# A change to a kernel

A Trainium2 kernel in raw Bass. Each change is traced through the code before it is run; then its result is given, and at the end why.

## The inputs

From the reference program:

~~~python
D_MODEL = 1024
BATCH = 1
SEQ = 512
DEPTH = 1
D_MIX = D_MODEL
D_ATT = D_MIX // 2
D_HYENA = D_MIX - D_ATT
DIFF_HEAD_DIM = 64
V_HEAD_DIM = 2 * DIFF_HEAD_DIM
N_DIFF_HEADS = D_ATT // V_HEAD_DIM
N_HYENA_GROUPS = 8
HYENA_GROUP_DIM = D_HYENA // N_HYENA_GROUPS
D_IN = 3 * D_ATT + 3 * D_HYENA
HYENA_SHORT_CONV = 3
HYENA_EMB_DIM = 33
HYENA_FILTER_ORDER = 64
HYENA_DECAY_TARGET = 1e-2
HYENA_FAST_DECAY = 0.3
HYENA_SLOW_DECAY = 1.5
D_FF = 2816
REL_BUCKETS = 32
REL_MAX_DIST = 128
Q_BLOCK = 128
RMS_EPS = 1e-6
kernel_name = "hymba_diffattn_hyena_macaron_encoder"
F32 = jnp.float32
_drawn_inputs = setup_inputs
def setup_inputs(seed: int = 0) -> dict:
    key = jax.random.key(seed)
    ks = iter(jax.random.split(key, 48))
    def nrm(shape, scale):
        return jax.random.normal(next(ks), shape, F32) * scale
    def gain(shape):
        return 1.0 + nrm(shape, 0.02)
    D, L, FO, E = D_MODEL, DEPTH, HYENA_FILTER_ORDER, HYENA_EMB_DIM
    return {
        "x": nrm((BATCH, SEQ, D), 1.0),
        "rel_bias": nrm((REL_BUCKETS, N_DIFF_HEADS), 0.2),
        "ffn1_norm": gain((L, D)),
        "ffn1_w_gate": nrm((L, D, D_FF), D ** -0.5),
        "ffn1_w_up": nrm((L, D, D_FF), D ** -0.5),
        "ffn1_w_down": nrm((L, D_FF, D), D_FF ** -0.5),
        "mix_norm": gain((L, D)),
        "w_in": nrm((L, D, D_IN), D ** -0.5),
        "lambda_q1": nrm((L, DIFF_HEAD_DIM), 0.1),
        "lambda_k1": nrm((L, DIFF_HEAD_DIM), 0.1),
        "lambda_q2": nrm((L, DIFF_HEAD_DIM), 0.1),
        "lambda_k2": nrm((L, DIFF_HEAD_DIM), 0.1),
        "diff_subln": gain((L, V_HEAD_DIM)),
        "hy_conv_w": nrm((L, HYENA_SHORT_CONV, 3 * D_HYENA), HYENA_SHORT_CONV ** -0.5),
        "hy_conv_b": nrm((L, 3 * D_HYENA), 0.02),
        "hy_f_w1": nrm((L, E, FO), E ** -0.5),
        "hy_f_b1": nrm((L, FO), 0.02),
        "hy_f_w2": nrm((L, FO, FO), FO ** -0.5),
        "hy_f_b2": nrm((L, FO), 0.02),
        "hy_f_w3": nrm((L, FO, FO), FO ** -0.5),
        "hy_f_b3": nrm((L, FO), 0.02),
        "hy_f_w4": nrm((L, FO, 2 * D_HYENA), FO ** -0.5),
        "hy_f_freq": gain((L, FO)),
        "hy_bias": nrm((L, D_HYENA), 1.0),
        "hy_out_norm": gain((L, D_HYENA)),
        "w_out": nrm((L, D_MIX, D), D_MIX ** -0.5),
        "ffn2_norm": gain((L, D)),
        "ffn2_w_gate": nrm((L, D, D_FF), D ** -0.5),
        "ffn2_w_up": nrm((L, D, D_FF), D ** -0.5),
        "ffn2_w_down": nrm((L, D_FF, D), D_FF ** -0.5),
        "final_norm": gain((D,)),
    }
def setup_inputs(seed=0):
    import zlib
    import numpy as np
    out = dict(_drawn_inputs(seed))
    spreads = {}
    factors = {'ffn1_norm': 4.617,
     'lambda_k1': 8.0,
     'lambda_q2': 8.0,
     'diff_subln': 7.276,
     'hy_conv_b': 2.856,
     'hy_f_b1': 3.487,
     'hy_f_b2': 3.319,
     'hy_f_b3': 2.706,
     'hy_f_freq': 5.004,
     'hy_out_norm': 5.692,
     'ffn2_norm': 8.0,
     'final_norm': 2.777}
    for name, (base, spread) in spreads.items():
        noise = np.random.default_rng([zlib.crc32(name.encode()), seed]).standard_normal(out[name].shape)
        drawn = base * np.exp(spread * noise) if base else spread * noise
        out[name] = __import__('jax').numpy.asarray(drawn.astype(out[name].dtype))
    for name, factor in factors.items():
        out[name] = (out[name] * factor).astype(out[name].dtype)
    return out
~~~

## The kernel

This version passes the check below. Parts that the changes do not touch are left out, as marked.

~~~python
from contextlib import ExitStack
import math
import numpy as np
import concourse.bass as bass
from concourse import mybir
F32 = mybir.dt.float32
F32R = mybir.dt.float32r
ALU = mybir.AluOpType
ACT = mybir.ActivationFunctionType
AX = mybir.AxisListType
P = 128
D = 1024
S = 512
FF = 2816
KD = D // P
NF = FF // P
NT = S // P
HEADS = 4
# ... lines 19 to 23 left out
FO = 64
# ... lines 25 to 30 left out
SPLIT = 2
N_FF1 = 0
N_DOWN1 = N_FF1 + 2 * NF
N_MIX = N_DOWN1 + 3 * KD
N_OUT = N_MIX + 6 * HEADS
N_FF2 = N_OUT + KD
N_DOWN2 = N_FF2 + 2 * NF
# ... lines 38 to 44 stand in the diff
FQ = S // 2
FORWARD_BANKS = [(0, 1, 4, 5), (6, 7, 3, 2)]
LONG_BANKS = (0, 1, 4, 5)
COLS = {}
_at = 0
for _name, _n in (("ffn1_norm", KD), ("mix_norm", KD), ("ffn2_norm", KD), ("final_norm", KD),
                  ("conv_w", 36), ("conv_b", 12), ("hy_bias", NG), ("hy_out_norm", NG),
                  ("subln", 1)):
    COLS[_name] = _at
    _at += _n
NCOLS = _at
# ... lines 56 to 58 left out
def build(nc, a, out):
    ctx = ExitStack()
    with ctx:
        def sem(name):
            return ctx.enter_context(nc.semaphore(name))
# ... lines 64 to 66 left out
        def place(name, shape, dt=F32, at=None):
            size = 4 * int(np.prod(shape[1:]))
            if at is None:
                at = top[0]
                top[0] += (size + 31) // 32 * 32
            t = nc.alloc_sbuf_tensor_at(name, shape, dt, offset=at)
            return t, at
        resid, _ = place("resid", [P, KD, S])
        x_hi, x_hi_at = place("x_hi", [P, KD, S], F32R)
        x_lo, x_lo_at = place("x_lo", [P, KD, S], F32R)
        raw, _ = place("raw", [P, RAW, 8, P])
        w_hi, _ = place("w_hi", [P, SPLIT, 8, P], F32R)
        w_lo, _ = place("w_lo", [P, SPLIT, 8, P], F32R)
        ident, _ = place("ident", [P, P])
        ones, _ = place("ones", [P, P])
        halves, _ = place("halves", [P, P])
        cols, _ = place("cols", [P, NCOLS])
        eps, _ = place("eps", [P, 1])
        rinv, _ = place("rinv", [P, S])
        ssq, _ = place("ssq", [P, S])
        lam_in, _ = place("lam_in", [P, 4, DK])
# ... lines 88 to 93 stand in the diff
        sin_t, _ = place("sin_t", [P, NT, FQ])
        cos_i, _ = place("cos_i", [P, 2, S])
        sin_i, _ = place("sin_i", [P, 2, S])
        act3, _ = place("act3", [FO, S])
        silu, silu_at = place("silu", [P, 2, S])
        mlp_u, tmp2_at = place("mlp_u", [FO, S])
        mlp_k, _ = place("mlp_k", [FO, S])
        _, vec_at = place("vec_room", [P, 2, S])
        hid_at = top[0]
        h_hi, _ = place("h_hi", [P, NF, S], F32R)
        h_lo, _ = place("h_lo", [P, NF, S], F32R)
# ... lines 105 to 108 left out
        hdiff, _ = place("hdiff", [P, NT, S])
        bias_w = S + 3 * P
        bias, bias_at = place("bias", [P, 2, bias_w])
        q_t, q_t_at = place("q_t", [P, S])
        k_t, k_t_at = place("k_t", [P, S])
        v_t, _ = place("v_t", [P, S])
        v_nat, _ = place("v_nat", [P, NT, P])
# ... lines 116 to 118 left out
        zpad, _ = place("zpad", [P, 3, 520])
        x0c, _ = place("x0c", [P, NG, S])
        vx, _ = place("vx", [P, NG, S])
        vx_nat, vx_nat_at = place("vx_nat", [P, NT, S])
        q_hi, _ = place("q_hi", [P, S], F32R)
        assert top[0] <= end
        q_lo, _ = place("q_lo", [P, S], F32R, at=q_t_at)
        k_lo, _ = place("k_lo", [P, S], F32R, at=k_t_at)
        sq, _ = place("sq", [P, 2, S], at=silu_at)
        logit, _ = place("logit", [P, 2, S], at=silu_at)
        prob, _ = place("prob", [P, 2, S], at=tmp2_at)
        conv, _ = place("conv", [P, 2, S], at=vec_at)
        vec, _ = place("vec", [HEADS, 2 * S], at=vec_at)
        decay, _ = place("decay", [P, NT, S], at=attn_at)
        decay_b, _ = place("decay_b", [P, S], at=attn_t_at)
        w4, _ = place("w4", [FO, 2 * D_HY], at=att_o_at)
        spec_p, _ = place("spec_p", [P, NT, S], at=attn_at)
        spec_q, _ = place("spec_q", [P, NT, S], at=attn_t_at)
        prod, _ = place("prod", [P, 8, S], at=hsum_at)
        sig, _ = place("sig", [P, 4, S], at=x_lo_at)
        even, _ = place("even", [P, 4, S], at=x_hi_at)
        row0, _ = place("row0", [1, 2, S], at=silu_at)
        hy_o, _ = place("hy_o", [P, NG, S], at=hsum_at + 4 * NT * S)
# ... lines 142 to 147 stand in the diff
        w2, _ = place("w2", [FO, FO], at=late_at + 4 * (S + FO))
        act_a, _ = place("act_a", [FO, 2, S], at=late_at + 4 * 2 * S)
        w3, _ = place("w3", [FO, FO], at=late_at + 4 * 4 * S)
        rel, _ = place("rel", [BUCKETS, HEADS], at=late_at + 4 * (4 * S + FO))
        onehot, _ = place("onehot", [BUCKETS, 2 * S], at=late_at + 4 * 5 * S)
        ma_hi, _ = place("ma_hi", [P, HEADS, S], F32R, at=q_t_at)
        ma_lo, _ = place("ma_lo", [P, HEADS, S], F32R, at=tmp2_at)
        mh_hi, _ = place("mh_hi", [P, NG, S], F32R, at=attn_at)
        mh_lo, _ = place("mh_lo", [P, NG, S], F32R, at=attn_t_at)
        squares, _ = place("squares", [P, HEADS, S], at=x_hi_at)
        squares_h, _ = place("squares_h", [P, NG, S], at=x_lo_at)
        x_fin, _ = place("x_fin", [P, KD, S], at=x_lo_at)
        o_nat, _ = place("o_nat", [P, NT, D], at=x_hi_at)
        rcol, _ = place("rcol", [P, 8], at=silu_at)
        bank = [ctx.enter_context(nc.psum_tensor(f"bank{i}", [P, S], F32)) for i in range(8)]
        vec_dram = nc.dram_tensor("vec_dram", [HEADS, 2 * S], F32, kind="Internal").ap()
        raw_landed = [sem(f"raw_landed{i}") for i in range(RAW)]
        w_hi_made, w_split, w_used = sem("w_hi_made"), sem("w_split"), sem("w_used")
        x_landed = [sem(f"x_landed{k}") for k in range(4)]
        gain_landed = sem("gain_landed")
        ident_landed, cols_landed, mlp_landed, lam_landed, dft_landed, late_landed, filt_landed = (
            sem(n) for n in ("ident_landed", "cols_landed", "mlp_landed", "lam_landed",
                             "dft_landed", "late_landed", "filt_landed"))
# ... lines 171 to 176 stand in the diff
        gate_scaled, gate_act, up_scaled, h_made, h_hi_made, h_split = (
            sem(n) for n in ("gate_scaled", "gate_act", "up_scaled", "h_made", "h_hi_made", "h_split"))
        mlp_sum, mlp_arg, mlp_act, vec_sum, vec_set = (
            sem(n) for n in ("mlp_sum", "mlp_arg", "mlp_act", "vec_sum", "vec_set"))
        lam_dot, lam_exp = sem("lam_dot"), sem("lam_exp")
        filt_sum, filt_read, filt_set = sem("filt_sum"), sem("filt_read"), sem("filt_set")
        qk_hi_made, qk_split = sem("qk_hi_made"), sem("qk_split")
        proj_read, score_sum, logit_set, max_set, prob_set, attn_set = (
            sem(n) for n in ("proj_read", "score_sum", "logit_set", "max_set", "prob_set", "attn_set"))
        v_turned, v_set, attn_turned, attn_t_set, pv_sum, att_o_set = (
            sem(n) for n in ("v_turned", "v_set", "attn_turned", "attn_t_set", "pv_sum", "att_o_set"))
        tap_set, conv_set, vx_set, vx_turned, vx_nat_set = (
            sem(n) for n in ("tap_set", "conv_set", "vx_set", "vx_turned", "vx_nat_set"))
        prod_set, prod_read, spec_q_set, pool_chain = (
            sem(n) for n in ("prod_set", "prod_read", "spec_q_set", "pool_chain"))
        kern_even, spec_even = sem("kern_even"), sem("spec_even")
        kern_sum, kern_set, dft_sum, spec_read, spec_set, long_sum, hy_o_set = (
            sem(n) for n in ("kern_sum", "kern_set", "dft_sum", "spec_read", "spec_set", "long_sum", "hy_o_set"))
        mix_wide = sem("mix_wide")
        mix_sq, mix_col_sum, mix_root, mix_inv, mix_spread, mix_scaled, mix_hi_made, mix_split = (
            sem(n) for n in ("mix_sq", "mix_col_sum", "mix_root", "mix_inv", "mix_spread", "mix_scaled",
                             "mix_hi_made", "mix_split"))
        fin_set, fin_turned, col_sum, col_root, rcol_set, out_even, out_odd = (
            sem(n) for n in ("fin_set", "fin_turned", "col_sum", "col_root", "rcol_set", "out_even", "out_odd"))
        dve_chain = sem("dve_chain")
        def wait(eng, s, count):
            if not (isinstance(count, int) and count <= 0):
                eng.wait_ge(s, count)
        def number(n0, stride=0, i=0):
            return n0 + i * stride if stride else n0
        def col(name, k=0):
            return cols[:, COLS[name] + k:COLS[name] + k + 1]
# ... lines 209 to 215 left out
        def _(sp):
            def load(src, kb, n0, stride=0, i=0):
                slot = n0 % RAW
                wait(sp, w_split, number(n0 - RAW + 1, stride, i))
                dst = raw[:, slot, 0:kb, :]
                if src.shape[1] != kb:
                    dst = dst.rearrange("p (k j) c -> p k (j c)", j=2)
                sp.dma_start(dst, src).then_inc(raw_landed[slot], 16)
            def others():
                sp.dma_start(z_t[:], a["c_z"]).then_inc(mlp_landed, 16)
                sp.dma_start(w1[:], a["hy_f_w1"][0]).then_inc(mlp_landed, 16)
                with nc.allow_non_contiguous_dma(reason="columns of constants"):
# ... lines 228 to 231 left out
                    for name, key in (("mix_norm", "mix_norm"), ("ffn2_norm", "ffn2_norm"),
# ... lines 233 to 235 left out
                        sp.dma_start(cols[:, COLS[name]:COLS[name] + src.shape[1]], src).then_inc(cols_landed, 16)
# ... lines 237 to 241 left out
                for k, name in enumerate(("lambda_q1", "lambda_k1", "lambda_q2", "lambda_k2")):
                    sp.dma_start(lam_in[:, k, :], a[name].to_broadcast([P, DK])).then_inc(lam_landed, 16)
# ... lines 244 to 249 left out
            def gate_up(wg, wu, n_first):
                g = wg.rearrange("(k p) f -> p k f", p=P)
                u = wu.rearrange("(k p) f -> p k f", p=P)
                def body(i):
# ... lines 254 to 262 stand in the diff
                w = wd.rearrange("(k p) d -> p k d", p=P)
                with sp.Fori(0, 2) as i:
                    for j in range(4):
# ... lines 266 to 272 stand in the diff
            w = a["w_in"][0].rearrange("(k p) f -> p k f", p=P)
            for h in range(HEADS):
                for m in range(6):
                    load(w[:, :, m * D_ATT + h * P:m * D_ATT + (h + 1) * P], KD, N_MIX + 6 * h + m)
            w = a["w_out"][0].rearrange("(k p) f -> p k f", p=P)
            for n, (part, pair) in enumerate(OUT_TILES):
                load(w[:, 4 * part:4 * part + 4, 2 * pair * P:2 * (pair + 1) * P], KD, N_OUT + n)
            gate_up(a["ffn2_w_gate"][0], a["ffn2_w_up"][0], N_FF2)
# ... lines 281 to 289 left out
        def _(pool):
            nc.gpsimd.memset(ones[:], 1.0).then_inc(consts_set, 1)
            nc.gpsimd.memset(eps[:], EPS).then_inc(consts_set, 1)
            nc.gpsimd.memset(halves[:], 0.0).then_inc(halves_zero, 1)
            pool.wait_ge(halves_zero, 1)
            nc.gpsimd.memset(halves[0:64, 0:64], 1.0).then_inc(consts_set, 1)
# ... lines 296 to 309 stand in the diff
            pool.wait_ge(vec_stored, 16)
            pool.wait_ge(w_used, N_MIX)
            nc.gpsimd.memset(zpad[:], 0.0).then_inc(pads_set, 1)
            for h in range(HEADS):
                wait(pool, logit_set, 2 * NT * (h - 1))
                toeplitz = bass.AP(vec_dram.tensor, vec_dram.offset + h * 2 * S, [[1, P], [1, bias_w]])
                pool.dma_start(bias[:, h % 2, :], toeplitz).then_inc(bias_landed[h % 2], 16)
# ... lines 317 to 322 left out
            for f in range(2):
# ... lines 324 to 333 left out
                if f == 0:
                    pool.wait_ge(prod_set, 2)
                    combine(row0[:, 1, :], prod[0:1, 1, :], prod[0:1, 3, :], ALU.subtract).then_inc(prod_read, 1)
                combine(spec_q[:, 2 * f, :], near, far, ALU.subtract)
# ... lines 338 to 344 left out
            squares(2)
            squares(3)
# ... lines 347 to 355 stand in the diff
                wait(act, w_used, number(n0 - SPLIT + 1, stride, i))
# ... lines 357 to 370 stand in the diff
                nc.scalar.activation(act3[:] if k == 2 else act_a[:, k, :], mlp_u[:], ACT.Sin).then_inc(mlp_act, 1)
            def gate_up(ffn, n_first, i, first=False, other=None):
                for b in range(2):
# ... lines 374 to 390 stand in the diff
                for j in range(4):
                    for c in range(3):
# ... lines 393 to 407 stand in the diff
                down(1, i)
            act.wait_ge(w_used, N_MIX)
# ... lines 410 to 412 left out
            def exps(h, qb):
                for c in range(2):
                    n = 2 * (NT * h + qb) + c
                    act.wait_ge(max_set, n + 1)
                    wait(act, attn_set, NT * h + qb)
                    nc.scalar.activation(prob[:, c, :], logit[:, c, :], ACT.Exp, bias=soft[:, c:c + 1],
                                         scale=-1.0, accum_out=soft[:, 2 + c:3 + c]).then_inc(prob_set, 1)
            def tap(h, m):
                act.wait_ge(proj_read, 6 * h + 3 + m + 1)
                if m:
                    wait(act, vx_set, h)
                dst = x0c[:, h, :] if m == 0 else conv[:, m - 1, :]
                nc.scalar.activation(dst, zpad[:, m, 1:S + 1], ACT.Identity, bias=col("conv_b", 4 * m + h),
                                     scale=col("conv_w", 12 + 4 * m + h)).then_inc(tap_set, 1)
# ... lines 427 to 430 left out
            def attended(h):
                for kt in range(NT):
                    act.wait_ge(attn_turned, NT * h + kt + 1)
                    nc.scalar.copy(attn_t[:, kt, :], bank[4 + kt % 2][:]).then_inc(attn_t_set, 1)
                act.wait_ge(pv_sum, h + 1)
                nc.scalar.copy(att_o[:, h, :].rearrange("p (t q) -> p t q", t=NT), back_to_front(bank[6][:])).then_inc(att_o_set, 1)
# ... lines 437 to 464 left out
            def mix_square(k):
                act.wait_ge(att_o_set if k < 4 else hy_o_set, k % 4 + 1)
                src, dst = (att_o, squares) if k < 4 else (hy_o, squares_h)
                nc.scalar.activation(dst[:, k % 4, :], src[:, k % 4, :], ACT.Square).then_inc(mix_sq, 1)
            def mix_rms(part):
# ... lines 470 to 472 left out
                nc.scalar.activation(mix_r[:, at:at + n], src, ACT.Sqrt, bias=eps[:],
                                     scale=1.0 / (64 if part == 2 else P)).then_inc(mix_root, 1)
# ... lines 475 to 479 left out
            def mix_hi(k):
                act.wait_ge(mix_scaled, k + 1)
                dst, gain = (ma_hi[:, k, :], col("subln")) if k < 4 else (mh_hi[:, k - 4, :], col("hy_out_norm", k - 4))
# ... lines 483 to 533 left out
            nc.scalar.activation(rcol[:, 0:NT], bank[7][:, 0:NT], ACT.Sqrt, bias=eps[:], scale=1.0 / D).then_inc(col_root, 1)
            act.wait_ge(rcol_set, 1)
            for t in range(NT):
                act.wait_ge(fin_turned, 2 * t + 1)
                nc.scalar.activation(o_nat[:, t, 0:4 * P], bank[2 * t][:], ACT.Copy, scale=rcol[:, 4 + t:5 + t]).then_inc(out_even, 1)
        @block.vector
        def _(dve):
# ... lines 541 to 545 left out
            def split(kb, n0, stride=0, i=0):
                slot, half = n0 % RAW, n0 % SPLIT
                dve.wait_ge(w_hi_made, number(n0 + 1, stride, i))
                nc.vector.tensor_tensor(w_lo[:, half, 0:kb, :], raw[:, slot, 0:kb, :],
                                        w_hi[:, half, 0:kb, :].bitcast(F32), ALU.subtract).then_inc(w_split, 1)
            def resid_add(s, j, stride=0, i=0):
                at = number(j, stride, i)
                per = PER_BLOCK[s]
                if s == 2:
                    dve.wait_ge(w_used, N_OUT + OUT_DONE[j // 2] + 1)
                    acc = bank[OUT_BANKS[j // 2][j % 2]][:]
                else:
                    dve.wait_ge(w_used, number(N_STAGE[s] + per * (j + 1), per * stride, i))
                    acc = bank[4 + j % 2][:]
                if s == 2:
                    ins = nc.vector.tensor_tensor(resid[:, at, :], resid[:, at, :], acc, ALU.add)
# ... lines 562 to 574 stand in the diff
                def turn(part):
                    link(nc.vector.scalar_tensor_tensor(mlp_u[:], mlp_k[:], -part, mlp_u[:], ALU.mult, ALU.add))
                def argument():
                    if k == 0:
                        dve.wait_ge(mlp_landed, 16 * 8)
                    dve.wait_ge(mlp_sum, k + 1)
                    link(nc.vector.tensor_scalar(mlp_u[:], bank[6][0:FO, :], mlp_c[:, k:k + 1], mlp_c[:, 3:4], ALU.add, ALU.mult))
                    link(nc.vector.tensor_scalar(mlp_k[:], mlp_u[:], 0.5 / math.pi, ROUND, ALU.mult, ALU.add))
                def turns():
                    link(nc.vector.tensor_scalar(mlp_k[:], mlp_k[:], ROUND, None, ALU.subtract))
                    turn(TWO_PI_PARTS[0])
                def rest():
                    turn(TWO_PI_PARTS[1])
                    turn(TWO_PI_PARTS[2])
                def clamp():
                    nc.vector.tensor_scalar(mlp_u[:], mlp_u[:], 3.1415925, -3.1415925, ALU.min, ALU.max).then_inc(mlp_arg, 1)
                return argument, turns, rest, clamp
            def gate_up(ffn, n_first, i, first=False, other=()):
                other = list(other) + [lambda: None] * 4
                for b in range(2):
# ... lines 595 to 603 stand in the diff
                    nc.vector.tensor_tensor(bank[b][:], bank[b][:], rinv[:], ALU.mult).then_inc(gate_scaled, 1)
                    if not early:
                        split(8, n + 2, 4, i)
# ... lines 607 to 613 stand in the diff
                    nc.vector.tensor_tensor(bank[2 + b][:], bank[2 + b][:], silu[:, b, :], ALU.mult).then_inc(h_made, 1)
                    dve.wait_ge(h_hi_made, number(f0 + 1, 2, i))
                    at = number(b, 2, i)
                    nc.vector.tensor_tensor(h_lo[:, at, :], bank[2 + b][:], h_hi[:, at, :].bitcast(F32),
                                            ALU.subtract).then_inc(h_split, 1)
                    other[2 * b + 1]()
            def down(s, i, last=False):
                for j in range(4):
                    for c in range(3):
                        if not (last and j == 3 and c == 2):
                            split(CHUNKS[(c + 1) % 3][1], N_STAGE[s] + 3 * j + c + 1, 12, i)
                    resid_add(s, j, 4, i)
                    if s < 3:
# ... lines 627 to 647 stand in the diff
            dve.wait_ge(lam_landed, 16 * 4)
# ... lines 649 to 655 stand in the diff
                down(1, i)
            def minus_lambda():
                dve.wait_ge(lam_exp, 1)
                link(nc.vector.tensor_tensor(lam[:, 4:5], lam[:, 3:4], lam[:, 2:3], ALU.subtract))
                link(nc.vector.tensor_scalar(lam[:, 5:6], lam[:, 4:5], LAMBDA_INIT, None, ALU.subtract))
            def project(h, m, dst):
                n = 6 * h + m
                dve.wait_ge(w_used, N_MIX + n + 1)
                src, r = bank[n % 2][:], rinv[:]
                if m == 0:
                    src, r = (x.rearrange("p (t q) -> p t q", t=NT) for x in (src, r))
                    dst = back_to_front(dst)
                nc.vector.tensor_tensor(dst, src, r, ALU.mult).then_inc(proj_read, 1)
            def split_qk(h, m):
                dve.wait_ge(qk_hi_made, 2 * h + m + 1)
                lo, src, hi = ((q_lo, q_t, q_hi), (k_lo, k_t, k_hi))[m]
                nc.vector.tensor_tensor(lo[:], src[:], hi[:].bitcast(F32), ALU.subtract).then_inc(qk_split, 1)
            def filters(t):
# ... lines 674 to 676 left out
                wait(dve, filt_set, 2 * t)
                nc.vector.tensor_tensor(hdiff[:, t, :], f, decay[:, t, :], ALU.mult).then_inc(filt_read, 1)
                nc.vector.tensor_tensor(back, b, decay_b[:] if t == 0 else decay[:, t, :], ALU.mult).then_inc(filt_read, 1)
                dve.wait_ge(filt_read, 2 * t + 2)
                nc.vector.tensor_tensor(hsum[:, t, :], hdiff[:, t, :], back, ALU.add).then_inc(filt_set, 1)
                nc.vector.tensor_tensor(hdiff[:, t, :], hdiff[:, t, :], back, ALU.subtract).then_inc(filt_set, 1)
# ... lines 683 to 705 left out
            def taps(h, m):
                dst = x0c[:, h, :] if m == 0 else conv[:, m - 1, :]
# ... lines 708 to 758 left out
            def mix_scale(k):
                dve.wait_ge(mix_spread, k + 1)
                dst = att_o[:, k, :] if k < 4 else hy_o[:, k - 4, :]
                nc.vector.scalar_tensor_tensor(dst, dst, (1.0 - LAMBDA_INIT) if k < 4 else 1.0, bank[MIX_BANK[k]][:],
                                               ALU.mult, ALU.mult).then_inc(mix_scaled, 1)
            def mix_lo(k):
                dve.wait_ge(mix_hi_made, k + 1)
                src, hi, lo, gain = ((att_o[:, k, :], ma_hi[:, k, :], ma_lo[:, k, :], col("subln")) if k < 4 else
# ... lines 767 to 778 left out
            def kernel_spectrum(k):
# ... lines 780 to 782 left out
                dst = kern_p if k < 2 else kern_q
# ... lines 784 to 808 left out
            def mult(dst, x, y):
                return nc.vector.tensor_tensor(dst, x, y, ALU.mult)
            for f in range(2):
# ... lines 812 to 850 left out
                nc.vector.tensor_tensor(spec_p[:, 2 * f + 1, :], near_a, far_a, ALU.subtract).then_inc(spec_set, 1)
# ... lines 852 to 873 left out
            gate_up(1, N_FF2, 0, first=True)
            with dve.Fori(1, NF // 2) as i:
                gate_up(1, N_FF2, i)
            down(3, 0)
            down(3, 1, last=True)
            dve.wait_ge(col_root, 1)
            nc.vector.reciprocal(rcol[:, 4:8], rcol[:, 0:4]).then_inc(rcol_set, 1)
            dve.wait_ge(rcol_set, 1)
            for t in range(NT):
                dve.wait_ge(fin_turned, 2 * t + 2)
# ... lines 884 to 890 stand in the diff
                for k, (hi, lo) in enumerate(operand):
                    if ready:
                        pe.wait_ge(ready[0], ready[1] + k + 1)
# ... lines 894 to 909 stand in the diff
                        sum_squares(2 * ffn)
                    tile(bank[2 + b][:], x_ops, n + 1, 4, i)
                    if other and b == 0:
# ... lines 913 to 919 stand in the diff
                             ready=(h_split, NF * (s // 2) + k0) if first and j == 0 else None)
            def mlp(k):
                src = (z_t[:], act_a[:, 0, :], act_a[:, 1, :])[k]
                if k == 0:
# ... lines 924 to 945 stand in the diff
            down(1, 1)
            def project(h, m):
                n = 6 * h + m
                wait(pe, proj_read, n - 1)
                tile(bank[n % 2][:], x_ops, N_MIX + n, ready=(x_split, KD) if n == 0 else None)
            def scores(h, qb):
                for c in range(2):
                    wait(pe, logit_set, 2 * (NT * h + qb) + c - 1)
# ... lines 954 to 967 left out
            def attend(h):
                pe.wait_ge(attn_set, NT * (h + 1))
                def turn(kt):
                    wait(pe, attn_t_set, NT * h + kt - 1)
# ... lines 972 to 977 left out
                wait(pe, att_o_set, h)
# ... lines 979 to 984 left out
            for h in range(HEADS):
                project(h, 0)
                if h == 0:
                    sum_squares(1)
# ... lines 989 to 995 stand in the diff
                            nc.tensor.matmul(bank[4 + 2 * (t % 2) + k][:], act3[:, of_parity(t)],
                                             w4[:, k * D_HY:(k + 1) * D_HY], start=True, stop=True).then_inc(filt_sum, 1)
# ... lines 998 to 1004 left out
                wait(pe, vx_nat_set, h)
                wait(pe, filt_read, 2 * NT)
# ... lines 1007 to 1026 left out
            def spread(k):
# ... lines 1028 to 1039 left out
                dst = bank[MIX_BANK[k]]
# ... lines 1041 to 1109 left out
            def out_half(n, jj):
                part, pair = OUT_TILES[n]
                hi, lo = ((ma_hi, ma_lo), (mh_hi, mh_lo))[part]
                half = n % SPLIT
                dst = bank[OUT_BANKS[pair][jj]][:]
# ... lines 1115 to 1121 left out
                if jj:
                    ins.then_inc(w_used, 1)
            pe.wait_ge(w_split, N_OUT + 1)
# ... lines 1125 to 1127 left out
            def out_1():
                pe.wait_ge(w_split, N_OUT + 2)
# ... lines 1130 to 1134 left out
            pe.wait_ge(w_split, N_OUT + 3)
# ... lines 1136 to 1144 left out
            for n in range(3, KD):
                pe.wait_ge(w_split, N_OUT + n + 1)
                if n == 6:
# ... lines 1148 to 1164 stand in the diff
                        pe.wait_ge(col_root, 1)
                    for j in range(4):
                        pe.wait_ge(fin_set, 4 * half + j + 1)
                        ins = nc.tensor.transpose(bank[2 * t + half][:, j * P:(j + 1) * P],
                                                  x_fin[:, 4 * half + j, t * P:(t + 1) * P], ident[:])
                    ins.then_inc(fin_turned, 1)
def constants():
# ... lines 1172 to 1185 left out
    hi, lo = math.log(1e-2) / 0.3, math.log(1e-2) / 1.5
# ... lines 1187 to 1221 left out
~~~

## The check

Each version is built for the chip and then run in the instruction-level simulator with its race detector on. The run must end, and the outputs must be finite and agree with the reference within bounds. A version can fail by a data race, a semaphore race, a deadlock, NaN or inf, wrong values, a read of memory that it has not written, or a refusal by the build. The simulator fills memory that was never written with NaN and refuses most reads of bytes that still belong to an earlier tile. The race detector takes semaphore waits and drains, with what follows from them, as order. Queue order serves between TensorE's matmuls and transposes, except in the row-tile case below; on another engine it does not order a compute instruction's write after an earlier compute instruction's read, whatever the distance. It also counts as data races, when nothing orders them, two engines on one PSUM bank and 32-partition quadrant, reads included; two matmuls from different row tiles of one tiling mode into one bank and quadrant; and two Pool instructions in which different Q7 cores both read or both write the same 16 partitions, the cores being counted from each operand's start partition. A wait on an engine's compute instruction covers its earlier compute instructions. Most reads of SBUF or PSUM bytes last written under another tensor's name are refused, padding included.

## Change 1, to the kernel above

~~~diff
--- before.py
+++ after.py
@@ -38,7 +38,9 @@
 N_END = N_DOWN2 + 3 * KD
 assert all(n % RAW == 0 for n in (N_DOWN1, N_MIX, N_OUT, N_FF2, N_DOWN2, N_END))
 MIX_BANK = (4, 5, 4, 3, 5, 4, 5, 4)
-X_BANKS = (3, 4, 5, 6)
+X_BANKS = (4, 5, 6, 1, 3, 7, 4, 5)
+KEPT_BY_ACT = 2
+WARM = 10
 OUT_TILES = [(0, 0), (0, 1), (0, 2), (1, 0), (1, 1), (1, 2), (0, 3), (1, 3)]
 OUT_DONE = [OUT_TILES.index((1, pair)) for pair in range(4)]
 OUT_BANKS = [(3, 6), (2, 7), (0, 1), (4, 5)]
@@ -88,6 +90,7 @@
         lam, _ = place("lam", [P, 8])
         mix_r, _ = place("mix_r", [P, 48])
         soft, _ = place("soft", [P, 8])
+        x_r, _ = place("x_r", [P, 16])
         mlp_c, _ = place("mlp_c", [FO, 4])
         k_hi, _ = place("k_hi", [P, S], F32R)
         cos_t, _ = place("cos_t", [P, NT, FQ])
@@ -142,6 +145,7 @@
         kern_p, _ = place("kern_p", [P, NT, S], at=x_hi_at + 4 * 4 * S)
         kern_q, _ = place("kern_q", [P, NT, S], at=x_lo_at + 4 * 4 * S)
         x_nat, _ = place("x_nat", [P, NT, D], at=hid_at)
+        gain_rows, _ = place("gain_rows", [KD, P], at=tmp2_at)
         late_at = hid_at + 4 * (2 * NF - 7) * S
         z_t, _ = place("z_t", [EMB, S], at=late_at)
         w1, _ = place("w1", [EMB, FO], at=late_at + 4 * S)
@@ -171,6 +175,9 @@
         vec_stored, stored = sem("vec_stored"), sem("stored")
         bias_landed = [sem(f"bias_landed{i}") for i in range(2)]
         consts_set, halves_zero, pads_set = sem("consts_set"), sem("halves_zero"), sem("pads_set")
+        gain_turned, gain_set, x_kept_act, x_kept = (
+            sem(n) for n in ("gain_turned", "gain_set", "x_kept_act", "x_kept"))
+        x_sq, x_root, x_inv, x_spread = (sem(n) for n in ("x_sq", "x_root", "x_inv", "x_spread"))
         x_turned, resid_set, resid_sq, ssq_added, x_hi_made, x_split = (
             sem(n) for n in ("x_turned", "resid_set", "resid_sq", "ssq_added", "x_hi_made", "x_split"))
         ssq_summed, root_made, rinv_made = sem("ssq_summed"), sem("root_made"), sem("rinv_made")
@@ -254,9 +261,18 @@
                     for b in range(2):
                         load(g[:, :, bass.ds((i * 2 + b) * P, P)], KD, n_first + 2 * b, 4, i)
                         load(u[:, :, bass.ds((i * 2 + b) * P, P)], KD, n_first + 2 * b + 1, 4, i)
-                body(0)
                 if n_first == N_FF1:
+                    load(g[:, :, 0:P], KD, 0)
+                    x_chunk(0)
+                    x_chunk(1)
+                    load(u[:, :, 0:P], KD, 1)
+                    x_chunk(2)
+                    x_chunk(3)
+                    load(g[:, :, P:2 * P], KD, 2)
+                    load(u[:, :, P:2 * P], KD, 3)
                     others()
+                else:
+                    body(0)
                 with sp.Fori(1, NF // 2) as i:
                     body(i)
             def down(wd, n_first):
@@ -266,7 +282,7 @@
                         for c, (k0, kb) in enumerate(CHUNKS):
                             load(w[:, k0:k0 + kb, bass.ds((i * 4 + j) * P, P)], kb, n_first + 3 * j + c, 12, i)
             x = a["x"][0].rearrange("(t p) d -> p t d", p=P)
-            for k in range(4):
+            def x_chunk(k):
                 sp.dma_start(x_nat[:, :, 2 * k * P:2 * (k + 1) * P], x[:, :, 2 * k * P:2 * (k + 1) * P]).then_inc(x_landed[k], 16)
             gate_up(a["ffn1_w_gate"][0], a["ffn1_w_up"][0], N_FF1)
             down(a["ffn1_w_down"][0], N_DOWN1)
@@ -296,14 +312,13 @@
             nc.gpsimd.memset(halves[64:128, 64:128], 1.0).then_inc(consts_set, 1)
             pool.wait_ge(consts_set, 4)
             def squares(s):
-                wait(pool, ssq_summed, s)
+                wait(pool, ssq_summed, s - 1)
                 nc.gpsimd.memset(ssq[:], 0.0).then_inc(ssq_added, 1)
                 with pool.Fori(0, KD // 2) as i:
                     for b in range(2):
-                        pool.wait_ge(resid_sq, number(KD * s + b + 1, 2, i))
-                        pool.wait_ge(ssq_added, number((KD + 1) * s + b + 1, 2, i))
+                        pool.wait_ge(resid_sq, number(KD * (s - 1) + b + 1, 2, i))
+                        pool.wait_ge(ssq_added, number((KD + 1) * (s - 1) + b + 1, 2, i))
                         nc.gpsimd.tensor_tensor(ssq[:], ssq[:], sq[:, b, :], ALU.add).then_inc(ssq_added, 1)
-            squares(0)
             pool.wait_ge(vec_set, 2)
             pool.dma_start(vec_dram, vec[:]).then_inc(vec_stored, 16)
             squares(1)
@@ -347,9 +362,7 @@
         @block.scalar
         def _(act):
             act.dma_start(ident[:], a["c_ident"]).then_inc(ident_landed, 16)
-            with nc.allow_non_contiguous_dma(reason="columns of constants"):
-                act.dma_start(cols[:, COLS["ffn1_norm"]:COLS["ffn1_norm"] + KD],
-                              a["ffn1_norm"].rearrange("o (k p) -> p (o k)", p=P)).then_inc(gain_landed, 16)
+            act.dma_start(gain_rows[:], a["ffn1_norm"].rearrange("o (k p) -> (o k) p", p=P)).then_inc(gain_landed, 16)
             def split(kb, n0, stride=0, i=0):
                 slot, half = n0 % RAW, n0 % SPLIT
                 act.wait_ge(raw_landed[slot], number(16 * (n0 // RAW + 1), 16 * stride // RAW, i))
@@ -357,14 +370,14 @@
                 nc.scalar.copy(w_hi[:, half, 0:kb, :], raw[:, slot, 0:kb, :]).then_inc(w_hi_made, 1)
             def resid_block(s, j, stride=0, i=0):
                 at = number(j, stride, i)
-                act.wait_ge(resid_set, number(KD * s + j + 1, stride, i))
-                wait(act, ssq_added, number((KD + 1) * s + j, stride, i))
+                act.wait_ge(resid_set, number(KD * (s - 1) + j + 1, stride, i))
+                wait(act, ssq_added, number((KD + 1) * (s - 1) + j, stride, i))
                 nc.scalar.activation(sq[:, j % 2, :], resid[:, at, :], ACT.Square).then_inc(resid_sq, 1)
                 if s < 3:
                     nc.scalar.activation(x_hi[:, at, :], resid[:, at, :], ACT.Copy,
                                          scale=cols[:, bass.ds(at + COLS[GAIN[s]], 1)]).then_inc(x_hi_made, 1)
             def root(s):
-                act.wait_ge(ssq_summed, s + 1)
+                act.wait_ge(ssq_summed, s)
                 nc.scalar.activation(rinv[:], bank[7][:], ACT.Sqrt, bias=eps[:], scale=1.0 / D).then_inc(root_made, 1)
             def mlp_sin(k):
                 act.wait_ge(mlp_arg, k + 1)
@@ -374,17 +387,25 @@
                     f0 = NF * ffn + b
                     n = n_first + 2 * b
                     early = first and b == 0
-                    if not (first and b == 1):
+                    head = early and ffn == 0
+                    if not (first and b == 1) and not head:
                         split(8, n + 1, 4, i)
                     if other and b == 0:
                         other()
-                    if early:
+                    if head:
+                        x_squares(0, 2)
+                        split(8, 2)
+                        x_squares(2, 4)
+                        x_roots()
+                        split(8, 3)
+                    elif early:
                         root(2 * ffn)
                         split(8, n + 2, 4, i)
                     act.wait_ge(gate_scaled, number(f0 + 1, 2, i))
                     wait(act, h_made, number(f0 - 1, 2, i))
                     nc.scalar.activation(silu[:, b, :], bank[b][:], ACT.Silu).then_inc(gate_act, 1)
-                    split(8, n + (3 if early else 2), 4, i)
+                    if not head:
+                        split(8, n + (3 if early else 2), 4, i)
                     act.wait_ge(h_made, number(f0 + 1, 2, i))
                     nc.scalar.copy(h_hi[:, number(b, 2, i), :], bank[2 + b][:]).then_inc(h_hi_made, 1)
             def down(s, i, last=False):
@@ -393,15 +414,39 @@
                         if not (last and j == 3 and c == 2):
                             split(CHUNKS[(c + 1) % 3][1], N_STAGE[s] + 3 * j + c + 1, 12, i)
                     resid_block(s, j, 4, i)
+            def x_high(j):
+                act.wait_ge(x_turned, j + 1)
+                nc.scalar.activation(x_hi[:, j, :], bank[X_BANKS[j]][:], ACT.Copy,
+                                     scale=col("ffn1_norm", j)).then_inc(x_hi_made, 1)
+            def x_keep(j):
+                act.wait_ge(x_split, j + 1)
+                nc.scalar.copy(resid[:, j, :], bank[X_BANKS[j]][:]).then_inc(x_kept_act, 1)
+            def x_squares(t0, t1):
+                for t in range(t0, t1):
+                    wait(act, x_sq, t)
+                    nc.scalar.activation(sq[:].rearrange("p b s -> p (b s)"), x_nat[:, t, :], ACT.Square,
+                                         accum_out=x_r[:, t:t + 1]).then_inc(x_sq, 1)
+            def x_roots():
+                act.wait_ge(x_sq, NT)
+                nc.scalar.activation(x_r[:, 4:8], x_r[:, 0:4], ACT.Sqrt, bias=eps[:], scale=1.0 / D).then_inc(x_root, 1)
             act.wait_ge(consts_set, 4)
-            act.wait_ge(gain_landed, 16)
-            for j in range(KD):
-                if j == 2:
-                    split(8, 0)
-                resid_block(0, j)
-            for i in range(4):
-                gate_up(0, N_FF1, i, first=i == 0, other=(lambda: mlp_sin(i - 1)) if i else None)
-            with act.Fori(4, NF // 2) as i:
+            nc.scalar.activation(x_r[:, 12:13], eps[:], ACT.Sqrt)
+            split(8, 0)
+            act.wait_ge(gain_set, 1)
+            x_high(0)
+            x_high(1)
+            split(8, 1)
+            x_high(2)
+            x_keep(0)
+            x_high(3)
+            x_keep(1)
+            for j in range(4, KD):
+                x_high(j)
+            for k in range(4):
+                act.wait_ge(x_landed[k], 16)
+            for i in range(5):
+                gate_up(0, N_FF1, i, first=i == 0, other=(lambda: mlp_sin(i - 2)) if i > 1 else None)
+            with act.Fori(5, NF // 2) as i:
                 gate_up(0, N_FF1, i)
             act.wait_ge(cols_landed, 16 * 10)
             with act.Fori(0, 2) as i:
@@ -562,13 +607,24 @@
                 else:
                     ins = nc.vector.scalar_tensor_tensor(resid[:, at, :], acc, 0.5, resid[:, at, :], ALU.mult, ALU.add)
                 ins.then_inc(resid_set, 1)
+            def x_low(j):
+                dve.wait_ge(x_hi_made, j + 1)
+                nc.vector.scalar_tensor_tensor(x_lo[:, j, :], bank[X_BANKS[j]][:], col("ffn1_norm", j),
+                                               x_hi[:, j, :].bitcast(F32), ALU.mult, ALU.subtract).then_inc(x_split, 1)
+            def x_inverse():
+                dve.wait_ge(x_root, 1)
+                nc.vector.reciprocal(x_r[:, 8:12], x_r[:, 4:8]).then_inc(x_inv, 1)
+            def x_rinv():
+                dve.wait_ge(x_spread, 1)
+                nc.vector.tensor_copy(rinv[:], bank[7][:]).then_inc(rinv_made, 1)
+                dve.wait_ge(rinv_made, 1)
             def resid_split(s, j, stride=0, i=0):
                 at = number(j, stride, i)
                 dve.wait_ge(x_hi_made, number(KD * s + j + 1, stride, i))
                 nc.vector.scalar_tensor_tensor(x_lo[:, at, :], resid[:, at, :], cols[:, bass.ds(at + COLS[GAIN[s]], 1)],
                                                x_hi[:, at, :].bitcast(F32), ALU.mult, ALU.subtract).then_inc(x_split, 1)
             def invert(s):
-                dve.wait_ge(root_made, s + 1)
+                dve.wait_ge(root_made, s)
                 nc.vector.reciprocal(rinv[:], rinv[:]).then_inc(rinv_made, 1)
                 dve.wait_ge(rinv_made, s + 1)
             def mlp_argument(k):
@@ -595,9 +651,15 @@
                     f0 = NF * ffn + b
                     n = n_first + 2 * b
                     early = first and b == 0
-                    if not (first and b == 1):
+                    head = early and ffn == 0
+                    if not (first and b == 1) and not head:
                         split(8, n + 1, 4, i)
-                    if early:
+                    if head:
+                        split(8, 2)
+                        x_inverse()
+                        split(8, 3)
+                        x_rinv()
+                    elif early:
                         split(8, n + 2, 4, i)
                         invert(2 * ffn)
                     dve.wait_ge(w_used, number(n + 1, 4, i))
@@ -607,7 +669,7 @@
                     other[2 * b]()
                     dve.wait_ge(w_used, number(n + 2, 4, i))
                     nc.vector.tensor_tensor(bank[2 + b][:], bank[2 + b][:], rinv[:], ALU.mult).then_inc(up_scaled, 1)
-                    if early:
+                    if early and not head:
                         split(8, n + 3, 4, i)
                     dve.wait_ge(gate_act, number(f0 + 1, 2, i))
                     dve.wait_ge(up_scaled, number(f0 + 1, 2, i))
@@ -627,21 +689,22 @@
                         resid_split(s, j, 4, i)
                     else:
                         at = number(j, 4, i)
-                        dve.wait_ge(resid_set, number(KD * s + j + 1, 4, i))
+                        dve.wait_ge(resid_set, number(KD * (s - 1) + j + 1, 4, i))
                         nc.vector.tensor_scalar(x_fin[:, at, :], resid[:, at, :],
                                                 cols[:, bass.ds(at + COLS["final_norm"], 1)], None, ALU.mult).then_inc(fin_set, 1)
-            dve.wait_ge(gain_landed, 16)
-            for j in range(KD + 1):
-                if j == 3:
-                    split(8, 0)
-                if j < KD:
-                    dve.wait_ge(x_turned, j + 1)
-                    nc.vector.tensor_copy(resid[:, j, :], bank[X_BANKS[j % 4]][:]).then_inc(resid_set, 1)
-                if j:
-                    dve.wait_ge(resid_set, j)
-                    resid_split(0, j - 1)
-            for i in range(3):
-                gate_up(0, N_FF1, i, first=i == 0, other=mlp_argument(i))
+            dve.wait_ge(gain_turned, 1)
+            nc.vector.tensor_copy(cols[:, COLS["ffn1_norm"]:COLS["ffn1_norm"] + KD], bank[2][:, 0:KD]).then_inc(gain_set, 1)
+            dve.wait_ge(gain_set, 1)
+            split(8, 0)
+            x_low(0)
+            x_low(1)
+            split(8, 1)
+            for j in range(2, KD):
+                x_low(j)
+            for j in range(KEPT_BY_ACT, KD):
+                nc.vector.tensor_copy(resid[:, j, :], bank[X_BANKS[j]][:]).then_inc(x_kept, 1)
+            for i in range(4):
+                gate_up(0, N_FF1, i, first=i == 0, other=mlp_argument(i - 1) if i else ())
             for k in range(2):
                 dve.wait_ge(vec_sum, k + 1)
                 nc.vector.tensor_copy(vec[:, k * S:(k + 1) * S], bank[4 + k][0:HEADS, :]).then_inc(vec_set, 1)
@@ -649,7 +712,7 @@
             for k in range(2):
                 nc.vector.tensor_tensor_reduce(lam_in[:, 2 * k, :], lam_in[:, 2 * k, :], lam_in[:, 2 * k + 1, :], 1.0, 0.0,
                                                ALU.mult, ALU.add, lam[:, k:k + 1]).then_inc(lam_dot, 1)
-            with dve.Fori(3, NF // 2) as i:
+            with dve.Fori(4, NF // 2) as i:
                 gate_up(0, N_FF1, i)
             dve.wait_ge(cols_landed, 16 * 10)
             with dve.Fori(0, 2) as i:
@@ -884,7 +947,7 @@
                 nc.vector.tensor_scalar(o_nat[:, t, 4 * P:], bank[2 * t + 1][:], rcol[:, 4 + t:5 + t], None, ALU.mult).then_inc(out_odd, 1)
         @block.tensor
         def _(pe):
-            def tile(dst, operand, n0, stride=0, i=0, first=True, last=True, ready=None):
+            def tile(dst, operand, n0, stride=0, i=0, first=True, last=True, ready=None, between=None):
                 half = n0 % SPLIT
                 pe.wait_ge(w_split, number(n0 + 1, stride, i))
                 kb = len(operand)
@@ -894,16 +957,26 @@
                     nc.tensor.matmul(dst, w_hi[:, half, k, :], hi, start=first and k == 0, stop=False)
                     nc.tensor.matmul(dst, w_hi[:, half, k, :], lo, start=False, stop=False)
                     ins = nc.tensor.matmul(dst, w_lo[:, half, k, :], hi, start=False, stop=last and k == kb - 1)
+                    if between and k == kb // 2:
+                        between()
                 ins.then_inc(w_used, 1)
             x_ops = [(x_hi[:, k, :], x_lo[:, k, :]) for k in range(KD)]
             h_ops = [(h_hi[:, k, :], h_lo[:, k, :]) for k in range(NF)]
             def sum_squares(s):
-                pe.wait_ge(ssq_added, (KD + 1) * (s + 1))
+                pe.wait_ge(ssq_added, (KD + 1) * s)
                 nc.tensor.matmul(bank[7][:], ones[:], ssq[:], start=True, stop=True).then_inc(ssq_summed, 1)
             def gate_up(ffn, n_first, i, first=False, other=None):
                 for b in range(2):
                     f0 = NF * ffn + b
                     n = n_first + 2 * b
+                    if first and ffn == 0:
+                        if b == 0:
+                            continue
+                        pe.wait_ge(x_kept, 2)
+                        tile(bank[1][:], x_ops, 2, between=x_spreads)
+                        pe.wait_ge(x_kept, 3)
+                        tile(bank[3][:], x_ops, 3)
+                        continue
                     wait(pe, h_split, number(f0 - 1, 2, i))
                     tile(bank[b][:], x_ops, n, 4, i, ready=(x_split, 16 * ffn) if first and b == 0 else None)
                     if first and b == 0:
@@ -913,7 +986,7 @@
                         other()
             def down(s, i, first=False):
                 for j in range(4):
-                    pe.wait_ge(resid_set, number(KD * s + j - 1, 4, i))
+                    wait(pe, resid_set, number(KD * (s - 1) + j - 1, 4, i))
                     for c, (k0, kb) in enumerate(CHUNKS):
                         tile(bank[4 + j % 2][:], h_ops[k0:k0 + kb], N_STAGE[s] + 3 * j + c, 12, i,
                              first=c == 0, last=c == 2,
@@ -924,22 +997,55 @@
                     pe.wait_ge(mlp_landed, 16 * 8)
                 wait(pe, mlp_act, k)
                 nc.tensor.matmul(bank[6][0:FO, :], (w1, w2, w3)[k][:], src, start=True, stop=True).then_inc(mlp_sum, 1)
+            def x_turn(k):
+                pe.wait_ge(x_landed[k], 16)
+                for j in (2 * k, 2 * k + 1):
+                    if j >= 6:
+                        pe.wait_ge(x_kept_act, j - 5)
+                        pe.wait_ge(x_split, j - 5)
+                    for t in range(NT):
+                        ins = nc.tensor.transpose(bank[X_BANKS[j]][:, t * P:(t + 1) * P], x_nat[:, t, j * P:(j + 1) * P], ident[:])
+                    ins.then_inc(x_turned, 1)
+            def x_part(n, ks):
+                for k in ks:
+                    pe.wait_ge(x_split, k + 1)
+                    hi, lo = x_ops[k]
+                    nc.tensor.matmul(bank[2 * n][:], w_hi[:, n, k, :], hi, start=k == 0, stop=False)
+                    nc.tensor.matmul(bank[2 * n][:], w_hi[:, n, k, :], lo, start=False, stop=False)
+                    ins = nc.tensor.matmul(bank[2 * n][:], w_lo[:, n, k, :], hi, start=False, stop=k == KD - 1)
+                if ks[-1] == KD - 1:
+                    ins.then_inc(w_used, 1)
+            def x_spreads():
+                pe.wait_ge(x_inv, 1)
+                pe.wait_ge(x_kept, 4)
+                for t in range(NT):
+                    ins = nc.tensor.matmul(bank[7][:, t * P:(t + 1) * P], x_r[:, 8 + t:9 + t].to_broadcast([P, P]), ident[:],
+                                           start=True, stop=True)
+                ins.then_inc(x_spread, 1)
+            pe.wait_ge(consts_set, 1)
+            for _ in range(WARM):
+                nc.tensor.matmul(bank[0][:, 0:P], ones[:], ones[:], start=True, stop=True)
             pe.wait_ge(ident_landed, 16)
-            for j in range(KD):
-                if j % 2 == 0:
-                    pe.wait_ge(x_landed[j // 2], 16)
-                wait(pe, resid_set, j - 3)
-                for t in range(NT):
-                    ins = nc.tensor.transpose(bank[X_BANKS[j % 4]][:, t * P:(t + 1) * P], x_nat[:, t, j * P:(j + 1) * P], ident[:])
-                ins.then_inc(x_turned, 1)
-            pe.wait_ge(consts_set, 4)
-            for i in range(3):
-                gate_up(0, N_FF1, i, first=i == 0, other=lambda: mlp(i))
+            pe.wait_ge(gain_landed, 16)
+            nc.tensor.transpose(bank[2][:, 0:KD], gain_rows[:], ident[0:KD, 0:KD]).then_inc(gain_turned, 1)
+            x_turn(0)
+            x_turn(1)
+            pe.wait_ge(w_split, 1)
+            x_part(0, (0, 1))
+            x_turn(2)
+            pe.wait_ge(w_split, 2)
+            x_part(1, (0, 1))
+            x_part(0, (2, 3))
+            x_turn(3)
+            x_part(0, (4, 5, 6, 7))
+            x_part(1, (2, 3, 4, 5, 6, 7))
+            for i in range(4):
+                gate_up(0, N_FF1, i, first=i == 0, other=(lambda: mlp(i - 1)) if i else None)
             pe.wait_ge(late_landed, 32)
             for k in range(2):
                 nc.tensor.matmul(bank[4 + k][0:HEADS, :], rel[:], onehot[:, k * S:(k + 1) * S],
                                  start=True, stop=True).then_inc(vec_sum, 1)
-            with pe.Fori(3, NF // 2) as i:
+            with pe.Fori(4, NF // 2) as i:
                 gate_up(0, N_FF1, i)
             pe.wait_ge(vec_set, 2)
             down(1, 0, first=True)
@@ -989,7 +1095,7 @@
                 project(h, 1)
                 if h == 0:
                     pe.wait_ge(filt_landed, 16 * 3)
-                    pe.wait_ge(root_made, 2)
+                    pe.wait_ge(root_made, 1)
                     for t in range(NT):
                         wait(pe, filt_read, 2 * (t - 1))
                         for k in range(2):
@@ -1148,17 +1254,17 @@
                     pe.wait_ge(mix_scaled, 8)
                 out_half(n, 0)
                 out_half(n, 1)
-            pe.wait_ge(resid_set, 2 * KD + 6)
+            pe.wait_ge(resid_set, KD + 6)
             gate_up(1, N_FF2, 0, first=True)
             with pe.Fori(1, NF // 2) as i:
                 gate_up(1, N_FF2, i)
             down(3, 0, first=True)
             down(3, 1)
-            pe.wait_ge(resid_set, 4 * KD)
+            pe.wait_ge(resid_set, 3 * KD)
             for t in range(NT):
                 for half in range(2):
                     if t == NT - 1 and half == 1:
-                        pe.wait_ge(ssq_added, 4 * (KD + 1))
+                        pe.wait_ge(ssq_added, 3 * (KD + 1))
                         for c in range(NT):
                             nc.tensor.matmul(bank[7][:, c:c + 1], ssq[:, c * P:(c + 1) * P], ones[:, 0:1],
                                              start=True, stop=True).then_inc(col_sum, 1)
~~~

### Trace

1. The hunks in order.
- Constants: `X_BANKS = (4, 5, 6, 1, 3, 7, 4, 5)`, `KEPT_BY_ACT = 2`, `WARM = 10`.
- New SBUF: `x_r` [P, 16]; `gain_rows` [8, 128] at `tmp2_at`, over `mlp_u`.
- Eight new semaphores: `gain_turned`, `gain_set`, `x_kept_act`, `x_kept`, `x_sq`, `x_root`, `x_inv`, `x_spread`.
- SP: loads 0 to 3 interleaved with `x_chunk(0..3)`.
- Pool: `squares(0)` removed, counts shifted to `s - 1`.
- ACT: `gain_rows` DMA; shifted counts; `head` path; `x_high`, `x_keep`, `x_squares`, `x_roots`; a dummy Sqrt; `mlp_sin(i - 2)`.
- DVE: `x_low`, `x_inverse`, `x_rinv`; gain copy from `bank[2]`; `x_kept` copies; `mlp_argument(i - 1)`.
- PE: `between`, `x_turn`, `x_part`, `x_spreads`, warm-up into `bank[0]`, gain transpose into `bank[2]`, shifted counts.

2. Gain path. The DMA writes `gain_rows`; PE waits `gain_landed` 16 and `ident_landed` 16, transposes [8, 128] with `ident[0:KD, 0:KD]` into `bank[2][:, 0:KD]`. DVE waits `gain_turned` 1, copies to `cols`, raises `gain_set`; ACT and DVE both wait `gain_set` 1. `x_part(1, ...)` overwrites bank 2 after `pe.wait_ge(w_split, 2)`, and DVE's `split(8, 1)` follows the copy. `mlp_u` overwrites `gain_rows` only in `argument()`, long after `gain_turned`. Ordered.

3. Warm-up. `pe.wait_ge(consts_set, 1)` replaces the wait for 4. Four memsets increment `consts_set`. Can a different increment meet the wait? All come from one engine, and the Trainium skill's "PSUM — Partial Sum Buffer" page calls the GpSimd queue strict FIFO, so the first count is `memset(ones)`. The GPSIMD warning that consecutive Pool instructions are no barrier between cores concerns starts; the increment fires on completion by all cores. The ten matmuls share bank 0 with `x_part(0)` in TensorE queue order, and `start=k == 0` resets it. `halves` is ordered for PE through ACT's `consts_set` 4 and `x_split`.

4. X banks: j=0..7 use banks 4, 5, 6, 1, 3, 7, 4, 5. Per block: PE `x_turned` j+1, ACT `x_high(j)`, `x_hi_made` j+1, DVE `x_low(j)`, `x_split` j+1. For j=0, 1 ACT's `x_keep` waits `x_split` j+1, so its read follows DVE's. `x_turn(3)` rewrites bank 4 (j=6) after `x_kept_act` 1 and `x_split` 1, bank 5 (j=7) after counts 2. For j=2..7 DVE copies after `x_low(7)`, which waited `x_hi_made` 8, so ACT has left those banks. `x_kept`: 1 is bank 6, 2 bank 1, 3 bank 3, 4 bank 7, 5 bank 4, 6 bank 5.

5. Next writers. Tile 2 into bank 1 waits `x_kept` 2; tile 3 into bank 3 waits 3; `x_spreads` into bank 7 waits 4. All three match. Do banks 6, 4, 5 have a guard? PE i=1, b=0 waits `h_split` ≥ 0−1+2 = 1, a DVE instruction after all six copies; `mlp(0)` and the `rel` matmuls come later. That wait closes them.

6. Weight splits. ACT order: 0, 1, 2, 3 (head), b=1 skips n+1 and does n+2 = 4, i=1 does 5, 6, 7, 8. DVE: 0, 1, 2, 3; `early` skips n+2, `head` skips n+3; b=1 does 4 (line 605 `if not early`). Each number once. `w_used`: `x_part(0, (4..7))` gives 1, `x_part(1, (2..7))` gives 2, tiles 2, 3 give 3, 4. ACT split 2 waits `w_used` 1, split 3 waits 2. `x_part(n)` uses half n, bank 2n, as b=0 requires. Banks 0 and 2 hold interleaved groups, but in separate banks, and the transposes go to other banks.

7. Deadlock test, prologue. ACT split 0 needs load 0; DVE split 0 gives `w_split` 1; PE `x_part(0,(0,1))` needs `x_split` 1, 2, which of the `x_turn` calls need only `x_turn(0)`. ACT `x_high(4)` needs `x_turn(2)`, reached after that. `x_turn(3)` needs `x_keep(0)`, `x_keep(1)`, both before `x_high(4)`. `x_part(0,(4..7))` needs `x_high(7)`, available. `RAW` is left out; `N_DOWN1` = 44 and `N_MIX` = 68 force it to divide 4, and with 4 loads 0 to 3 have no wait.

8. Deadlock test, head. ACT: squares 0, 1, split 2 (`w_used` 1), squares 2, 3, roots, split 3 (`w_used` 2). DVE: split 2, `x_inverse` (`x_root` 1), split 3, `x_rinv` (`x_spread` 1). PE tile 2 needs `w_split` 3, then at k=4 `x_inv` 1; neither depends on tile 2. `x_rinv` then releases `gate_scaled`. No cycle. `ins` in `tile` is rebound through k=7, so `w_used` sits on the last matmul.

9. `x_r`. `x_squares` writes `sq` [P, 1024] from `x_nat[:, t, :]` after all four `x_landed` waits; `wait(act, x_sq, t)` orders the rewrites. `x_roots` waits `x_sq` 4, reads columns 0:4, writes 4:8; DVE writes 8:12 after `x_root`. The dummy writes column 12, never read; `eps` is set by `consts_set` 4. Silu overwrites the `sq` bytes after ACT's `x_sq` 4 wait. `h_hi` block 0 overwrites `x_nat` after `h_made` 1, which follows `w_used` 2 and so every transpose, and after the `x_sq` wait.

10. Spread values. lhsT[k, m] = r[t·128+k], rhs = ident, so out[m, n] = r[t·128+n]: the token's inverse rms on every partition, column t·128+n, matching the transposed layout. Each `start=True` clears bits only; earlier column data stays and nothing accumulates. Is a step-0 stationary operand legal? Partition step is one row, the dtype is fp32; the Trainium skill does not say whether a zero free step is accepted for TensorE. Left open.

11. `rinv`. `x_rinv` gives `rinv_made` 1; `invert(1)` waits `root_made` 1 and `rinv_made` 2. `root(1)` waits `ssq_summed` 1, now the first; `root(2)` waits 2. `pe.wait_ge(root_made, 1)` is `root(1)`, as before the shift. Bank 7's next write, `sum_squares(1)`, follows many later DVE waits.

12. Shifted counts. `down(1)` makes `resid_set` 1..8. PE waits j−1+4i: j=2 needs 1 (bank 4 read of j=0); i=1, j=0 needs 3. j=0, 1 at i=0 have no wait; `vec_set` 2 guards banks 4, 5. `number` with `Fori` index returns an expression; PE `down` calls use ints. Pool s=1: `resid_sq` b+1+2i up to 8, `ssq_added` to 9; `sum_squares(1)` waits 9, s=2 waits 18, final 27. ACT `ssq_added` j: j=2 waits 2, the add of block 0. `KD + 6` = 14 and `3 * KD` = 24 match the removal of eight increments. `resid[:, 0:2]`, written by ACT, is read by DVE after many `w_hi_made` waits. `x_split` still totals 8 per stage.

13. MLP shift. PE `mlp(0..2)` at i=1..3, DVE `mlp_argument` at i=1..3, ACT `mlp_sin` at i=2..4: the same one-trip lag. DVE i=2 `argument` rewrites `mlp_u` after `mlp_sum` 2, which waited `mlp_act` 1. Loop starts 4, 4, 5 leave no trip missed. The first Pool memset of `ssq` has no reader before it.

14. No unordered access, cycle or count mismatch was found. Space grows by 64 bytes per partition. The riskiest new access is the rewrite of banks 4 and 5 in `x_turn(3)`, closed by `pe.wait_ge(x_kept_act, j - 5)` with `x_split`. The open items are the broadcast lhsT and the early `consts_set` wait. The version is expected to pass.

Verdict before the run: it passes the check (chance of passing: 76 in 100).

### Result

The version passed the check.

## Why change 1 passed

A near version failed with a data race:

~~~text
PsumBankConflict: PSUM bank conflict (core 0): DVE READ(bank4) and the earlier Activation READ(bank4) both use PSUM bank 4, partitions 0-31, and nothing orders them: the earlier instruction is Activation instruction #7 and engine DVE is only synchronized with Activation instructions through #5.
Prior Instruction I-682 : ACT TensorCopy out=[dt.float32@resid_49_set:[[4096, 128], [1, 512]]] in=[dt.float32@bank4_set:[[512, 128], [1, 512]]]  update:S[x_kept_act]++1
[cut]
~~~

From that version to this one:

~~~diff
--- before.py
+++ after.py
@@ -420,7 +420,9 @@
                                      scale=col("ffn1_norm", j)).then_inc(x_hi_made, 1)
             def x_keep(j):
+                act.wait_ge(x_split, j + 1)
                 nc.scalar.copy(resid[:, j, :], bank[X_BANKS[j]][:]).then_inc(x_kept_act, 1)
             def x_squares(t0, t1):
                 for t in range(t0, t1):
+                    wait(act, x_sq, t)
                     nc.scalar.activation(sq[:].rearrange("p b s -> p (b s)"), x_nat[:, t, :], ACT.Square,
                                          accum_out=x_r[:, t:t + 1]).then_inc(x_sq, 1)
@@ -434,8 +436,10 @@
             x_high(0)
             x_high(1)
+            split(8, 1)
+            x_high(2)
             x_keep(0)
-            split(8, 1)
+            x_high(3)
             x_keep(1)
-            for j in range(2, KD):
+            for j in range(4, KD):
                 x_high(j)
             for k in range(4):
~~~

The tight spot is the double reading of the transposed x blocks. `x_high(j)` (ScalarE), `x_low(j)` (VectorE) and, for j = 0 and 1, `x_keep(j)` (ScalarE) all read `bank[X_BANKS[j]]`. The Trainium skill's page "PSUM — Partial Sum Buffer" states that two engines on one bank and quadrant collide even when both only read; the check counts this as a race, and the message agrees.

`x_low(j)` follows `x_high(j)` through `dve.wait_ge(x_hi_made, j + 1)`. `x_keep(j)` follows `x_low(j)` through `act.wait_ge(x_split, j + 1)`, so the three reads form a chain.

The near version lacked that wait and issued `x_keep(0)` straight after `x_high(1)`. The message names the ScalarE copy from `bank4` into `resid` that updates `x_kept_act`, against a DVE read of bank 4. That read is `x_low(0)`, the first DVE instruction on that bank, since the next one, `x_low(6)`, waits for a ScalarE instruction issued after the copy. DVE had waited only for an earlier ScalarE instruction, so nothing ordered it with the copy. The passing version also moves `x_keep(0)` behind `x_high(2)` and `x_keep(1)` behind `x_high(3)`; the wait, not the move, gives the order.

`wait(act, x_sq, t)` was added too, ordering the repeated writes of `sq`; no run of a version lacking only that line is shown.

The trace in hindsight. Step 4 decided it: "ACT's `x_keep` waits `x_split` j+1, so its read follows DVE's", the wait whose absence failed the near version. The result settles two doubts for the build and simulator: the `to_broadcast([P, P])` stationary operand of step 10 was accepted and gave right values, and `consts_set` 1 in step 3 raised no semaphore race; neither was run on the chip. Step 7 traced only the case of `RAW` as 4, where the assert also allows 1 or 2. Step 13 rests on `mlp` and `mlp_argument`, which are printed in the kernel and the diff; `link`, which `mlp_argument` calls, is left out. Step 14 ranked the `x_turn(3)` rewrite above the read-against-read pair that the near version broke.

To carry over. When a change lets ScalarE and VectorE both read a result directly from one PSUM bank, list every reader of that bank and check that each pair on different engines is chained by a semaphore wait, reads against reads included.
